# A change to a kernel

A Trainium2 kernel in raw Bass. Each change is traced through the code before it is run; then its result is given, and at the end why.

## The inputs

From the reference program:

~~~python
D_MODEL = 1024
BATCH = 1
SEQ = 2048
DEPTH = 1
DEC_BATCH = 8
DEC_SEQ = 8
PAST_LEN = 4096
PAGE_SIZE = 128
N_MIXERS = 4
W_GRP = D_MODEL // N_MIXERS
D_IN = 9 * W_GRP
LRU_HEADS = 4
LRU_HD = W_GRP // LRU_HEADS
LRU_CONV = 4
LRU_C = 8.0
SCONV_W = 3
S5_CH = 16
S5_GROUPS = W_GRP // S5_CH
S5_STATE = 64
ATT_HEADS = 4
HEAD_DIM = W_GRP // ATT_HEADS
PATTERNS = ((128, 1), (512, 4), (2048, 16))
MAX_WINDOW = 2048
Q_BLK = 128
REL_BUCKETS = 32
REL_MAX_DIST = 2048
N_GROUPS = 4
EXP_PER_GROUP = 8
N_EXPERTS = N_GROUPS * EXP_PER_GROUP
TOP_K = 2
D_EXPERT = 512
MOE_BLK = 128
EPS = 1e-6
NEG = -1e30
kernel_name = 'hybrid_parallel_groups_decode_step'
~~~

The reference program's inputs, by name, type and shape:

~~~text
x_prompt: float32 [1, 2048, 1024]
x_sample: float32 [8, 8, 1024]
c_prompt: float32 [1, 1024]
c_sample: float32 [8, 1024]
state_lru_h: float32 [1, 8, 256]
state_lru_conv: float32 [1, 8, 3, 256]
state_sconv: float32 [1, 8, 2, 256]
state_s5_re: float32 [1, 8, 16, 64]
state_s5_im: float32 [1, 8, 16, 64]
cache_win_k: float32 [1, 8, 2048, 4, 64]
cache_win_v: float32 [1, 8, 2048, 4, 64]
rel_bias: float32 [32, 4]
mod_w: float32 [1, 1024, 6144]
mod_b: float32 [1, 6144]
norm_mix: float32 [1, 1024]
norm_ffn: float32 [1, 1024]
w_in: float32 [1, 1024, 2304]
lru_conv_w: float32 [1, 4, 256]
lru_conv_b: float32 [1, 256]
lru_wa: float32 [1, 4, 64, 64]
lru_ba: float32 [1, 256]
lru_wx: float32 [1, 4, 64, 64]
lru_bx: float32 [1, 256]
lru_lambda: float32 [1, 256]
sconv_w: float32 [1, 3, 256]
s5_log_dt: float32 [1, 16]
s5_a_re: float32 [1, 16, 64]
s5_a_im: float32 [1, 16, 64]
s5_b_re: float32 [1, 16, 64, 16]
s5_b_im: float32 [1, 16, 64, 16]
s5_c_re: float32 [1, 16, 16, 64]
s5_c_im: float32 [1, 16, 16, 64]
s5_d: float32 [1, 256]
s5_glu_w: float32 [1, 256, 512]
s5_glu_b: float32 [1, 512]
q_norm: float32 [1, 64]
k_norm: float32 [1, 64]
out_norm: float32 [1, 1024]
w_out: float32 [1, 1024, 1024]
router_g_w: float32 [1, 1024, 4]
router_g_b: float32 [1, 4]
router_e_w: float32 [1, 1024, 32]
router_e_b: float32 [1, 32]
moe_w_gate: float32 [1, 32, 1024, 512]
moe_w_up: float32 [1, 32, 1024, 512]
moe_w_down: float32 [1, 32, 512, 1024]
~~~

## The kernel

This version passes the check below. Parts that the changes do not touch are left out, as marked.

~~~python
from contextlib import ExitStack
import numpy as np
import concourse.bass as bass
from concourse import mybir
F32 = mybir.dt.float32
I32 = mybir.dt.int32
ALU = mybir.AluOpType
ACT = mybir.ActivationFunctionType
AX = mybir.AxisListType
P = 128
D = 1024
KT = D // P
TP = 2048
NB, NS = 8, 8
T = TP + NB * NS
W = 256
NT = -(-T // P)
# ... lines 18 to 22 left out
NC = NCP + NB
GH = 8
# ... lines 25 to 44 left out
HB = 64
RUNB = T // 128 + 1
NBLK = 32 * RUNB + 1
LOW, HIGH = slice(0, HB), slice(HB, P)
# ... lines 49 to 66 left out
def ring_plan(schedule, tiles):
    base, n = {}, 0
    for step in schedule:
        base[step] = n
        n += tiles.get(step[0], 0)
    return base
def build(nc, A, O):
    with ExitStack() as ctx:
        sems = {}
        def S(name):
            name = AGAIN.get(name, name)
            if name not in sems:
                sems[name] = ctx.enter_context(nc.semaphore(name))
            return sems[name]
        def linker(eng, name):
            count = [0]
            def link(ins):
                count[0] += 1
                ins.then_inc(S(name), 1)
                eng.wait_ge(S(name), count[0])
            return link
        arena = ctx.enter_context(nc.sbuf_tensor("arena", [P, 53200], F32))
        top = [0]
        def take(n, at=None):
            if at is None:
                at = top[0]
                top[0] += n
            assert at + n <= 53200, (at, n)
            return arena[:, at:at + n]
        bank = [ctx.enter_context(nc.psum_tensor(f"bank{i}", [P, 512], F32)) for i in range(8)]
# ... lines 97 to 107 left out
        lg = take(NT * 36).rearrange("p (i n) -> p i n", i=NT)
        zero = lg.rearrange("p i n -> p (i n)")[:, 0:512]
        s5_at = top[0]
# ... lines 111 to 115 left out
        ff_at = top[0]
        ff = take(GH * 9 * 16).rearrange("p (g d c) -> p g d c", g=GH, d=9)
        toep = take(GH * P).rearrange("p (g m) -> p g m", g=GH)
        emat_at = top[0]
        emat = take(GH * P).rearrange("p (g m) -> p g m", g=GH)
        emat2 = take(GH * P).rearrange("p (g m) -> p g m", g=GH)
        hfin_at = top[0]
# ... lines 123 to 125 left out
        h_at = top[0]
        hT = take(KT * T).rearrange("p (k t) -> p k t", k=KT)
        w_at = top[0]
        wz = take(3 * 1024).rearrange("p (n k m) -> p n k m", n=3, k=KT)
        zst = take(2 * T).rearrange("p (n t) -> p n t", n=2)
        m_at = top[0]
        BW = 2144
        buf = [take(BW) for _ in range(9)]
        m_end = top[0]
# ... lines 135 to 137 left out
        v_at = top[0]
# ... lines 139 to 147 left out
        top[0] = s5_at + 3072
        grow = take(3072).rearrange("p (n d) -> p n d", n=3)
        ts = take(2056, s5_at + 3072)
        mw = take(48).rearrange("p (n h) -> p n h", n=12)
# ... lines 152 to 155 left out
        assert top[0] <= h_at
        top[0] = h_at
# ... lines 158 to 160 left out
        kc_at = top[0]
# ... lines 162 to 165 left out
        vc_at = top[0]
        xt = take(2 * 1024).rearrange("p (n d) -> p n d", n=2)
        x1 = take(2 * 1024).rearrange("p (n d) -> p n d", n=2)
        h2 = take(2 * 1024).rearrange("p (n d) -> p n d", n=2)
        h2T = take(2 * 1024).rearrange("p (n k t) -> p n k t", n=2, k=KT)
        vc = take(2 * 2560, vc_at).rearrange("p (n k c) -> p n k c", n=2, k=10)
        vn = take(512, vc_at + 5120).rearrange("p (b c) -> p b c", b=2)
# ... lines 173 to 178 stand in the diff
        nrow = take(1024)
        assert top[0] <= m_at
        top[0] = m_at
# ... lines 182 to 184 left out
        grow_s = take(3072, m_at).rearrange("p (n d) -> p n d", n=3)
# ... lines 186 to 189 left out
        assert top[0] <= 53200
# ... lines 191 to 193 left out
        top[0] = rt_at
        tri = take(P)
        io32 = take(32)
        oh1, oh2, em, tt, R = (take(P).rearrange("p (i e) -> p i e", i=4) for _ in range(5))
# ... lines 198 to 202 left out
        pay = take(NT * 8).bitcast(I32).rearrange("p (i k w) -> p i k w", i=NT, k=2)
        payf = take(NT * 8, top[0] - NT * 8).rearrange("p (i k w) -> p i k w", i=NT, k=2)
        slot = take(24).rearrange("p (n i k) -> p n i k", n=3, k=2)
        rowi = take(NT * 2).bitcast(I32).rearrange("p (i k) -> p i k", k=2)
# ... lines 207 to 210 left out
        assert top[0] <= kc_at
# ... lines 212 to 215 left out
        yb = take(2 * 1024, vc_at + 6144).rearrange("p (s d) -> p s d", s=2)
# ... lines 217 to 219 left out
        top[0] = s5_at
# ... lines 221 to 223 left out
        hh = take(512)
# ... lines 225 to 230 left out
        cur_at = top[0]
# ... lines 232 to 234 left out
        assert top[0] <= h_at
# ... lines 236 to 259 left out
        att_d = dram("att_d", (2, TP, 264))
# ... lines 261 to 266 left out
        def tile(i):
            return ([("qkv", i)] if i < NT else []) + ([("qkn", i - 1)] if 1 <= i <= NT else []) + ([("qkt", i - 2)] if i >= 2 else [])
        SCHEDULE = [("mod",), ("norm1",), *(("z", i, c) for c in range(3) for i in range(2)), ("modp", 0),
# ... lines 270 to 280 left out
        BLOCKS = []
        for c in range(4):
            for n in range(4 * c, 4 * c + 4):
                k0 = max(n - 1, 0)
                BLOCKS.append((0, c, slice(n * QB, (n + 1) * QB), slice(k0 * QB, (n + 1) * QB), range(k0, n + 1)))
            for r in range(4):
                BLOCKS.append((1, c, slice(r + 4 * QB * c, r + 4 * (QB * (c + 1) - 1) + 1, 4),
                               slice(r, r + 4 * (QB * (c + 1) - 1) + 1, 4), range(4 * r, 4 * r + c + 1)))
        NU = 4 * len(BLOCKS)
        def unit(u):
            pair = [("au", u), ("au", u + 1)] if u % 2 == 0 else []
            return [(f, n) for f, n in [("ao", u - 3), *pair, ("at", u - 1), ("ap", u - 2)] if 0 <= n < NU]
        VPART = ((0, 4), (4, 8), (8, 11))
        def sample(u):
            out = []
            if u in (28, 56):
                out.append(("so", u // 28 - 1))
            hf, n = divmod(u, 28)
            if hf < 2:
                for f, first in (("sS", 3), ("sV", 18)):
                    for p in range(2):
                        if 0 <= n - first - 6 * p < 3:
                            out.append((f, 2 * hf + p, n - first - 6 * p))
                if n == 13:
                    out += [("sB", hf), ("sE", hf)]
                if 15 <= n < 18:
                    out.append(("sT", hf, n - 15))
            return out
        def tiles(i, j):
            out = [[("pe", i - 1, 1), ("x", i - 1), ("m1", i + 1)],
# ... lines 311 to 314 left out
                   [("mo", i + 1)],
# ... lines 316 to 326 stand in the diff
                out.append(("pre",))
# ... lines 328 to 335 left out
        ROUTE.setdefault((NT + 1, 2), []).extend([("w1",)] + [(f, 4) for f in RSTEPS] + [("ut",)])
        FIRST_ROW = 48
        for u in range(FIRST_ROW + 8 * (NT + 4)):
            i, j = divmod(u - FIRST_ROW, 8)
            SCHEDULE += unit(u) + sample(u) + (tiles(i - 2, j) if i >= 0 else [])
        B7 = {s: n for n, s in enumerate(s for s in SCHEDULE if s[0] in ("mo", "t", "l", "rk"))}
        SCHEDULE += [("moe",)]
        def batch(b):
            return range(4 * b, min(4 * b + 4, NT))
        ZN = {s[1:]: n for n, s in enumerate(s for s in SCHEDULE if s[0] == "z")}
        TILES = {"A": 10, "s5prep": 4, "s5a": 4, "s5b": 5, "s5c": 8, "outA": 5, "outB": 5, "outC": 5, "glu": 10, "qkt": 1, "tab": 7}
        base = ring_plan(SCHEDULE, TILES)
# ... lines 348 to 367 left out
        def barrier(eng):
# ... lines 369 to 377 left out
                    eng.sem_inc(S("second_part"), 1)
# ... lines 379 to 384 stand in the diff
            for name, before, n in signals:
# ... lines 386 to 402 left out
        def _(sp):
# ... lines 404 to 469 left out
            def qkt(step, i):
                r, t0 = rows(i), i * P
# ... lines 472 to 475 left out
            def bar(step, n):
                if n == 1:
                    for q in range(3):
                        sp.wait_ge(S(f"st_k{q}"), 16 * len(range(q, NT, 3)))
                    sp.wait_ge(S("st_qkT"), 16 * NT)
# ... lines 481 to 505 left out
            def ldq(step, c):
# ... lines 507 to 509 left out
                sp.wait_ge(S("st_qkT"), 16 * min(4 * c + 4, NT))
# ... lines 511 to 517 left out
            def att_out(step, u):
                if u % 4 == 3:
# ... lines 520 to 523 left out
                    sp.dma_start(dst, ost[:, bk % 2]).then_inc(S(f"st_att{bk % 2}"), 16)
            def smp_out(step, hf):
# ... lines 526 to 537 stand in the diff
                    sp.wait_ge(S("st_smp"), 32)
                    for b in range(NB):
# ... lines 540 to 551 stand in the diff
                    sp.wait_ge(S("x1_ready"), i - 1)
                sp.dma_start(xt[0:r, i % 2], A["x"][t0:t0 + r]).then_inc(S(f"ld_xt{i % 2}"), 16)
            def sample_rows(out, c, done):
                rows_of = mod_d[1:9, c * D:(c + 1) * D]
# ... lines 556 to 567 stand in the diff
            def weights_of(e, free):
                s = e % 2
# ... lines 570 to 574 left out
            def pre(step):
                sp.wait_ge(S("att_s"), NU)
                sp.wait_ge(S("att_pv"), NU)
                weights_of(0, None)
            def stored(step):
# ... lines 580 to 584 left out
                sp.wait_ge(S("b7_free"), B7["l", NT - 1] + 1)
                weights_of(1, None)
                sp.dma_start(grow_s[0:64, 0], O["y"][TP:T]).then_inc(S("ld_fin"), 16)
                sample_rows(grow_s[0:64, 1], 5, "ld_fin")
# ... lines 589 to 595 left out
            run({"mod": mod, "modp": modp, "z": z, "wq": wq, "qkv": qkv, "qkt": qkt, "tabl": tabl, "tabs": tab, "ldq": ldq, "bar": bar,
                 "ao": att_out, "so": smp_out, "ma": row_att, "mx": row_in, "xt": row_x, "st": row_out, "grow": grows,
                 "pre": pre, "w1": stored, "moe": moe})
        @block.gpsimd
        def _(pool):
# ... lines 601 to 612 left out
            def load_xa(j):
                xa = ztile(XA, j)
                pool.dma_start(buf[5][:, 3:3 + TP], xa[:, 0:TP]).then_inc(S("ld_lru"), 16)
                pool.dma_start(buf[5][:, 3 + TP:3 + TP + 88].rearrange("p (b s) -> p b s", b=NB)[:, :, 3:11],
                               xa[:, TP:T].rearrange("p (b s) -> p b s", b=NB)).then_inc(S("ld_lru"), 16)
            def load_ga(j):
                pool.dma_start(buf[6][:, 0:T], ztile(GA, j)).then_inc(S("ld_ga"), 16)
            def gluo(step):
                pool.wait_ge(S("mx_full"), base["glu", 1] + 10)
                load_xa(0)
                load_ga(0)
            def conv(step, j):
                rows, st = slice(j * P, j * P + P), stage_a(j)
# ... lines 626 to 630 left out
                pool.dma_start(O["p_lru_conv"][rows], st[:, 9:12]).then_inc(S("st_mix"), 16)
                pool.dma_start(O["s_lru_conv"][rows], st[:, 12:36].rearrange("p (b s) -> p b s", b=NB)).then_inc(S("st_mix"), 16)
# ... lines 633 to 636 left out
            def scan(step, j):
                rows, st = slice(j * P, j * P + P), stage_a(j)
                pool.wait_ge(S("lru_h"), j + 1)
                pool.dma_start(O["p_lru_h"][rows], st[:, 0:1], allow_slow_non_contiguous=True).then_inc(S("st_mix"), 16)
                pool.dma_start(O["s_lru_h"][rows], st[:, 1:9]).then_inc(S("st_mix"), 16)
# ... lines 642 to 645 left out
            def sconv(step, j):
                rows, st = slice(j * P, j * P + P), stage_b(j)
# ... lines 648 to 650 left out
                pool.dma_start(O["p_sconv"][rows], st[:, 0:2]).then_inc(S("st_mix"), 16)
                pool.dma_start(O["s_sconv"][rows], st[:, 2:18].rearrange("p (b s) -> p b s", b=NB)).then_inc(S("st_mix"), 16)
# ... lines 653 to 655 left out
            def outA(step):
                pool.wait_ge(S("mx_full"), base["outA",] + 5)
# ... lines 658 to 674 left out
            def s5_out(step, j):
                pool.wait_ge(S("s5_y"), j + 1)
                pool.wait_ge(S("s5_fin"), j + 1)
                yb = buf[7 + j][:, 0:GH * NC].rearrange("p (g n) -> p g n", g=GH)
                yd = y5_d[j].rearrange("(g c) (s n) -> s c g n", c=SC, s=CL)
                for s in range(CL):
                    pool.dma_start(yd[s], yb[16 * s:16 * s + 16]).then_inc(S("st_y5"), 16)
# ... lines 682 to 701 left out
            def smp(step):
# ... lines 703 to 712 left out
                def values(b):
# ... lines 714 to 716 left out
                    pool.dma_start(vn[0:8, b % 2], O["v"][TP + 8 * b:TP + 8 * b + 8]).then_inc(S(f"ld_vc{b % 2}"), 16)
# ... lines 718 to 722 left out
                pool.dma_start(nrow, A["nffn"].broadcast_to([P, D])).then_inc(S("ld_rows"), 16)
# ... lines 724 to 727 left out
                for q, c in enumerate((2, 4, 3)):
                    pool.dma_start(grow[:, q], mod_d[0:1, c * D:(c + 1) * D].broadcast_to([P, D])).then_inc(S("ld_rows"), 16)
            def rinit(step):
                pool.wait_ge(S("att_pT"), NU)
                pool.wait_ge(S("att_pv"), NU)
                link(pool.memset(dflt, 0))
                link(pool.iota(dflt[:, :, 1], pattern=[[0, NBLK - 1]], base=T, channel_multiplier=1))
# ... lines 735 to 745 stand in the diff
                link(pool.affine_select(out=tri, in_=tri, compare_op=ALU.is_gt, fill=0.0, base=0, pattern=[[1, P]], channel_multiplier=-1))
                pool.sem_inc(S("route_const"), 1)
            def scatter(step, b):
                if b == 0:
                    pool.wait_ge(S("st_dflt"), 32)
# ... lines 751 to 757 stand in the diff
            def moe(step):
# ... lines 759 to 771 left out
                def add(n, s):
# ... lines 773 to 783 left out
                    pool.indirect_dma_start(out=O["y"], out_offset=bass.IndirectOffsetOnAxis(ap=sidx[:, s:s + 1], axis=0),
                                            in_=yb[:, s], in_offset=None, compute_op=ALU.add).then_inc(S("acc"), 16)
# ... lines 786 to 794 left out
                pool.wait_ge(S("st_tok"), 16 * 2 * NT)
# ... lines 796 to 812 left out
                pool.dma_start(grow_s[0:64, 2], O["y"][T + P:T + P + 64]).then_inc(S("ld_sums"), 16)
                pool.wait_ge(S("y_fin"), 1)
                pool.dma_start(O["y"][TP:T], grow_s[0:64, 2]).then_inc(S("st_fin"), 16)
# ... lines 816 to 819 left out
        def _(act):
# ... lines 821 to 825 left out
            def s5par(step):
# ... lines 827 to 831 left out
                link(act.activation(s5p[:, 13], s5p[:, 4], ACT.Exp, scale=float(CL)))
# ... lines 833 to 836 left out
            def norm1(step):
# ... lines 838 to 845 left out
                def rstd(*cs):
                    for c in cs:
                        t0, w = CHUNKS[c]
                        act.wait_ge(S("norm1_mm"), c + 1)
                        link(act.activation(rst1[:, t0:t0 + w], bank[SUMB[c]][:, 0:w], ACT.Ln, bias=eps_c, scale=1.0 / D))
                    t = slice(CHUNKS[cs[0]][0], CHUNKS[cs[-1]][0] + CHUNKS[cs[-1]][1])
                    link(act.activation(rst1[:, t], rst1[:, t], ACT.Exp, scale=-0.5))
                    act.sem_inc(S("norm1_rstd"), len(cs))
                def affine(c):
# ... lines 855 to 857 left out
                    for k in range(AFK):
                        link(act.activation(hT[:, k, t0:t0 + w], hT[:, k, t0:t0 + w], ACT.Identity,
                                            bias=modT[:, k, 0:1], scale=1.0))
# ... lines 861 to 918 left out
            def s5_out(step, j):
                for g in range(GH):
                    n = base[step] + g
# ... lines 922 to 930 left out
            def glu(step, h):
                for m in (2 * h, 2 * h + 1):
                    for c, (t0, w) in enumerate(CHUNKS):
                        n = base[step] + 5 * (m % 2) + c
# ... lines 935 to 945 left out
            def out(step):
                act.wait_ge(S("mixer_done"), done_before(step[0]))
                for c, (t0, w) in enumerate(CHUNKS):
                    n = base[step] + c
                    act.wait_ge(S("mx_full"), n + 1)
                    link(act.activation(buf[2][:, t0:t0 + w], mx(n)[:, 0:w], ACT.Ln, bias=eps_c, scale=1.0 / W))
                    act.sem_inc(S(f"mx_free{n % RB}"), 1)
                link(act.activation(buf[2][:, 0:T], buf[2][:, 0:T], ACT.Exp, scale=-0.5))
                act.sem_inc(S("out_rstd"), 1)
            def qkv(step, i):
                r, t0 = rows(i), i * P
# ... lines 957 to 966 left out
            def qkn(step, i):
                r = rows(i)
# ... lines 969 to 971 left out
            def qkt(step, i):
                r = rows(i)
                n = base[step]
# ... lines 975 to 985 left out
            def tab(step):
                for c in range(7):
                    w = min(512, L1 + L2 + L3 - 512 * c)
                    n = base[step] + c
# ... lines 990 to 999 left out
            def att_turned(step, u):
                if u % 2:
                    w = 128 * len(BLOCKS[u // 4][4])
                    act.wait_ge(S("att_pT"), u + 1)
                    if u >= 4:
                        act.wait_ge(S("att_pv"), u - 3)
# ... lines 1006 to 1011 left out
            def smp_turned(step, hf, q):
# ... lines 1013 to 1015 left out
                if q == 2:
# ... lines 1017 to 1033 stand in the diff
                for k in range(2):
                    link(act.activation(odt[:, i % 2, k, 0:r], bank[7][:, k * P:k * P + r], ACT.Copy, scale=V("out_norm", 6 + k)))
# ... lines 1036 to 1042 stand in the diff
                    act.wait_ge(S("b7_full"), B7["t", i - 2, 1] + 1)
# ... lines 1044 to 1061 stand in the diff
            def gate_exp(step, b):
# ... lines 1063 to 1076 left out
            def moe(step):
# ... lines 1078 to 1081 left out
                def silu(n):
# ... lines 1083 to 1089 left out
                    with act.Else():
                        ready()
                        act.activation(gs[LOW], bank[2][HIGH, :], ACT.Silu).then_inc(S("silu"), 1)
                def out(n, s):
# ... lines 1094 to 1097 left out
                    with act.If(entry(act, two, n) > 0):
                        ready()
                        act.copy(yb[:, s, 512:1024], bank[5][:, :]).then_inc(S("yA"), 1)
                    with act.Else():
                        ready()
                        act.copy(yb[LOW, s, 512:1024], bank[5][HIGH, :]).then_inc(S("yA"), 1)
                def scale(n, s):
# ... lines 1105 to 1107 left out
                    act.activation(fac, g2p, ACT.Identity, bias=curf[:, s, 1:2], scale=curf[:, s, 0:1]).then_inc(S("fac_ready"), 1)
                def body(it):
                    last = isinstance(it, int) and it == LAST
                    for s in range(2):
# ... lines 1112 to 1116 left out
                        scale(n, s)
# ... lines 1118 to 1129 left out
        def _(dve):
            link = linker(dve, "dve_own")
            TT, STT, TS = dve.tensor_tensor, dve.scalar_tensor_tensor, dve.tensor_scalar
            def bc(ap, w):
                return ap.unsqueeze(2).broadcast_to([ap.shape[0], ap.shape[1], w])
            def s5par(step):
# ... lines 1136 to 1142 left out
                def reduce_angle(dst, shift):
                    link(TS(dst, ang, shift, None, ALU.add))
                    link(TS(mag, dst, float(0.5 / np.pi), 12582912.0, ALU.mult, ALU.add))
                    link(TS(mag, mag, 12582912.0, None, ALU.subtract))
                    link(STT(dst, mag, -6.28125, dst, ALU.mult, ALU.add))
                    link(STT(dst, mag, float(-(2 * np.pi - 6.28125)), dst, ALU.mult, ALU.add))
# ... lines 1149 to 1445 left out
            def gluy(step):
                dve.wait_ge(S("ld_glu"), 16 * 5)
                for j in range(2):
                    y, u = buf[j][:, 0:T], buf[2 + j][:, 0:T]
                    link(STT(y, u, V("s5_d", j), y, ALU.mult, ALU.add))
# ... lines 1451 to 1458 left out
            def out(step):
                row = {"outAn": 0, "outBn": 2, "outCn": 4}[step[0]]
                dve.wait_ge(S("out_rstd"), OUTN[step[0][:-1]])
                for j in range(2):
                    o = buf[OUTS[step[0][3]][j]][:, 0:T]
                    link(STT(o, o, V("out_norm", row + j), buf[2][:, 0:T], ALU.mult, ALU.mult))
                dve.sem_inc(S("out_normed"), 1)
                dve.sem_inc(S("mixer_done"), 1)
            def qkv(step, i):
                r = rows(i)
# ... lines 1469 to 1476 left out
            def qkn(step, i):
                r = rows(i)
# ... lines 1479 to 1489 left out
            def att_max(step, u):
# ... lines 1491 to 1495 left out
                if u % 4 == 0 and u >= 8:
                    dve.wait_ge(S(f"st_att{(u // 4) % 2}"), 16 * (u // 8))
                if u >= 4:
                    dve.wait_ge(S("att_pT"), u - 3)
                dve.wait_ge(S("att_s"), u + 1)
                m = ost[:, (u // 4) % 2, u % 4, 64:65]
                link(dve.tensor_tensor_reduce(out=ssb[:, u % 4, 0:w], in0=bank[u % 2][:, 0:w], in1=tab[:, tab.shape[1] - w:],
                                              scale=1.0, scalar=-3e38, op0=ALU.add, op1=ALU.max, accum_out=m))
                link(TS(nmax[:, u % 4:u % 4 + 1], m, -1.0, None, ALU.mult))
                dve.sem_inc(S("att_max"), 1)
            def att_turned(step, u):
                if u % 2 == 0:
                    w = 128 * len(BLOCKS[u // 4][4])
                    dve.wait_ge(S("att_pT"), u + 1)
                    if u >= 4:
                        dve.wait_ge(S("att_pv"), u - 3)
                    link(dve.tensor_copy(pt[:, u % 4, 0:w], bank[2 + u % 2][:, 0:w]))
                    dve.sem_inc(S("att_ptV"), 1)
            def att_out(step, u):
                if u % 4 == 3:
                    bk = u // 4
                    dve.wait_ge(S("att_pv"), u + 1)
                    link(dve.tensor_copy(ost[:, bk % 2, :, 0:64], bank[4][:, 0:256].rearrange("p (h c) -> p h c", h=4)))
                    dve.sem_inc(S("att_o"), 1)
            def smp(step):
                dve.wait_ge(S("ld_q4"), 16)
                link(dve.memset(qb, 0.0))
                for hp in range(2):
                    for hx in range(2):
                        rr = slice(64 * hx, 64 * hx + 64)
                        link(dve.tensor_copy(qb[rr, :, hp, 8 * (2 * hp + hx):8 * (2 * hp + hx) + 8],
                                             qkT[rr, hp, TP:T].rearrange("p (b s) -> p b s", b=NB)))
# ... lines 1528 to 1543 left out
            def smp_out(step, hf):
# ... lines 1545 to 1549 left out
                    dve.wait_ge(S("st_smp"), 16)
                link(dve.tensor_reduce(so, sov.rearrange("p (h c) -> p c h", h=4), AX.X, ALU.add))
# ... lines 1552 to 1564 stand in the diff
                mm_, d1, d2 = (mw[:, n] for n in (1, 2, 3))
                link(TT(mm_, m[:, 0, :, 64], m[:, 1, :, 64], ALU.max))
                link(TT(d1, m[:, 0, :, 64], mm_, ALU.subtract))
# ... lines 1568 to 1581 stand in the diff
                    link(dve.reciprocal(den, den))
# ... lines 1583 to 1590 left out
                ss = mw[0:r, 9, 0:1]
                link(dve.tensor_tensor_reduce(out=osq[0:r], in0=o, in1=o, scale=1.0, scalar=0.0, op0=ALU.mult, op1=ALU.add, accum_out=ss))
# ... lines 1593 to 1599 stand in the diff
                link(dve.reciprocal(ss, ss))
# ... lines 1601 to 1633 stand in the diff
                link(dve.tensor_reduce(top_[:, 0:n], src, AX.X, ALU.max))
                link(TT(tmp, src, bc(top_[:, 0:n], w), ALU.is_equal))
                link(TT(tmp, tmp, iota, ALU.mult))
                link(dve.tensor_reduce(mn[:, 0:n], tmp, AX.X, ALU.min))
                link(TT(dst, iota, bc(mn[:, 0:n], w), ALU.is_equal))
            def route_group(step, b):
                n, i0 = len(batch(b)), 4 * b
                if b == 0:
                    dve.wait_ge(S("route_const"), 1)
                    link(dve.tensor_copy(io32, io_i[:, 0:32]))
                    link(dve.tensor_copy(nP, io_i[:, 32:33]))
                    link(TS(cbase, io32, 64.0, float(RUNB * P), ALU.add, ALU.mult))
# ... lines 1646 to 1653 stand in the diff
                first_max(o4, g, m1, x4, n, 4)
                link(TT(x4, g, bc(m1[:, 0:n], 4), ALU.subtract))
# ... lines 1656 to 1658 left out
            def route_first(step, b):
                n = len(batch(b))
                first_max(oh1[:, 0:n], em[:, 0:n], m1, tt[:, 0:n], n, 32)
                link(STT(em[:, 0:n], oh1[:, 0:n], -2e30, em[:, 0:n], ALU.mult, ALU.add))
            def route_second(step, b):
# ... lines 1664 to 1672 stand in the diff
                n, i0 = len(batch(b)), 4 * b
                dve.wait_ge(S("rt_e"), b + 1)
                g, p, x = gp[:, 0:n], p1[:, 0:n], dif[:, 0:n]
                link(dve.tensor_reduce(g, gx[:, 0:n], AX.X, ALU.add))
                link(dve.reciprocal(g, g))
# ... lines 1678 to 1686 stand in the diff
                dve.wait_ge(S("rt_mm"), b + 1)
                for i in range(n):
                    link(TT(R[:, i], rk[:, 0, i], cnt, ALU.add))
                    link(TT(cnt, cnt, rk[:, 1, i], ALU.add))
                for k, oh in enumerate((oh1, oh2)):
# ... lines 1692 to 1697 left out
                link(STT(p, c, -float(P), s, ALU.mult, ALU.add))
                link(STT(rowi[:, i0:i0 + n].rearrange("p i k -> p (i k)"), p, float(NBLK), c, ALU.mult, ALU.add))
                dve.sem_inc(S("dest_ready"), 1)
            def units(step):
# ... lines 1702 to 1710 left out
                link(STT(ohu, starts, nP, le, ALU.is_le, ALU.subtract))
# ... lines 1712 to 1716 left out
                link(STT(rem, b, -float(MOEB), cn, ALU.mult, ALU.add))
                link(STT(q8[:, 0:1], ex, float(RUNB), b, ALU.mult, ALU.add))
# ... lines 1719 to 1725 left out
                link(STT(q8[:, 3:4], fl, -2.0, exc, ALU.mult, ALU.add))
# ... lines 1727 to 1731 left out
                link(TS(fl[0:1], fl[0:1], 12582912.0, None, ALU.subtract))
# ... lines 1733 to 1743 stand in the diff
                    dve.tensor_copy(xgT[:, s, 0:4], bank[0][:, :].rearrange("p (k t) -> p k t", k=4)).then_inc(S("xtV"), 1)
                def hidden(n):
# ... lines 1746 to 1750 left out
                    with dve.If(entry(dve, two, n) > 0):
                        ready()
                        TT(hh, gs, bank[3][:, :], ALU.mult).then_inc(S("h_ready2"), 1)
                    with dve.Else():
                        ready()
                        TT(hh[LOW], gs[LOW], bank[3][LOW, :], ALU.mult).then_inc(S("h_ready2"), 1)
# ... lines 1757 to 1760 left out
                def out(n, s):
                    def scaled(rr):
# ... lines 1763 to 1766 left out
                        TT(yb[rr, s, 0:512], bank[4][rr, :], fac[rr, 0:512], ALU.mult).then_inc(S("yH"), 1)
                        dve.wait_ge(S("yA"), n + 1)
                        TT(yb[rr, s, 512:1024], yb[rr, s, 512:1024], fac[rr, 512:1024], ALU.mult).then_inc(S("yV"), 1)
# ... lines 1770 to 1789 left out
                link(TT(grow_s[0:64, 2], grow_s[0:64, 2], grow_s[0:64, 1], ALU.mult))
                link(TT(grow_s[0:64, 2], grow_s[0:64, 2], grow_s[0:64, 0], ALU.add))
                dve.sem_inc(S("y_fin"), 1)
            run({"modp": modp, "s5par": s5par, "norm1": norm1, "Ac": conv, "Ap": lru, "As": scan, "B": sconv, "s5tab": s5tab,
                 "s5prep": s5prep, "s5a": s5_in, "s5b": s5_turn, "gluy": gluy, "gluo": gluo, "outAn": out, "outBn": out, "outCn": out,
                 "qkv": qkv, "qkn": qkn, "bar": barrier(dve),
                 "au": att_max, "at": att_turned, "ao": att_out, "smp": smp, "sB": smp_max, "so": smp_out, "growv": grows,
# ... lines 1797 to 1799 left out
        def _(pe):
# ... lines 1801 to 1938 left out
            def qkv(step, i):
                r, t0 = rows(i), i * P
# ... lines 1941 to 1952 left out
            def qkt(step, i):
                r = rows(i)
                n = base[step]
# ... lines 1956 to 1960 left out
            def tab(step):
                pe.wait_ge(S("ld_tab"), 32)
                for c in range(7):
                    w = min(512, L1 + L2 + L3 - 512 * c)
                    n = base[step] + c
                    mx_take(pe, n)
                    mm(mx(n)[0:4, 0:w], rbx[0:33], tabc[0:33, 512 * c:512 * c + w], start=True, stop=True).then_inc(S("mx_full"), 1)
            def att_scores(step, u):
# ... lines 1969 to 1975 left out
                mm(bank[u % 2][:, 0:128 * len(vt)], qkT[rr, h // 2, q], qkT[rr, 2 + h // 2, k], start=True, stop=True).then_inc(S("att_s"), 1)
# ... lines 1977 to 1984 left out
            def att_pv(step, u):
# ... lines 1986 to 1991 left out
                for c, t in enumerate(vt):
                    ins = mm(bank[4][:, 64 * h:64 * h + 64], pt[:, u % 4, c * P:(c + 1) * P], v[:, t, 64 * h:64 * h + 64],
                             start=(c == 0), stop=(c == len(vt) - 1))
                ins.then_inc(S("att_pv"), 1)
            def smp_scores(step, pair, c):
# ... lines 1997 to 2002 left out
                if hf and p == 0:
                    pe.wait_ge(S("smp_pt"), 3)
                    if c == 2:
                        pe.wait_ge(S("smp_o"), 1)
# ... lines 2007 to 2011 left out
                if c == 2:
                    for hp in range(2):
                        for b, rr in two:
                            ins = mm(bank[7][rr, 256:264], qb[:, b, hp, :], qkT[:, 2 + hp, TP + 8 * b:TP + 8 * b + 8],
# ... lines 2016 to 2025 left out
            def smp_pv(step, pair, part):
# ... lines 2027 to 2032 left out
                for c in range(*VPART[part]):
                    for b, rr in two:
                        if c < 10:
                            mm(bank[7][rr, 0:256], spt[:, c, rr], vc[:, b % 2, c, :], start=(c == 0), stop=False, tile_position=(0, rr.start))
                        else:
# ... lines 2038 to 2044 stand in the diff
                else:
                    pe.wait_ge(S("smp_o"), 2)
                for k in range(2):
# ... lines 2048 to 2054 stand in the diff
                    if i:
                        pe.wait_ge(S("prj_free"), 2 * i - 1 + q)
# ... lines 2057 to 2061 left out
                    l = mixl[:, i % 2, k, 0:r] if k < 6 else odt[:, i % 2, k - 6, 0:r]
                    ins = mm(bank[5 + q][0:r], l, wo[:, k, 512 * q:512 * q + 512], start=(k == 0), stop=(k == KT - 1))
# ... lines 2064 to 2070 stand in the diff
                    kk = 4 * q + k
# ... lines 2072 to 2078 stand in the diff
                    mm(bank[7][0:r, 0:36], h2T[:, i % 2, k, 0:r], rw[:, k, :], start=(k == 0), stop=False)
# ... lines 2080 to 2088 left out
            def units(step):
                pe.wait_ge(S("ut_ready"), 1)
                pe.wait_ge(S("prj_free"), 2 * NT)
                pe.transpose(bank[6][0:8, 0:P], q8, ident).then_inc(S("ut_mm"), 1)
            def moe(step):
# ... lines 2094 to 2106 left out
                def choose(f, n, s, names):
                    own, t, w = entry(pe, used, n), entry(pe, two, n), entry(pe, par, n)
                    with pe.If(own > 0):
# ... lines 2110 to 2121 left out
                def up(n, s, w, full):
# ... lines 2123 to 2135 left out
                    for k in range(KT):
                        gate = mm(bank[2][HIGH, :], xgT[:, s, k, LOW], wg[w][:, k, :], start=(k == 0), stop=(k == KT - 1), tile_position=(0, HB))
                        rise = mm(bank[3][LOW, :], xgT[:, s, k, LOW], wu[w][:, k, :], start=(k == 0), stop=(k == KT - 1), tile_position=(0, 0))
                    gate.then_inc(S("g_mm"), 1)
                    rise.then_inc(S("u_mm"), 1)
                def hturn(n):
                    hq = hh.rearrange("p (q k) -> p k q", k=4)
# ... lines 2143 to 2148 left out
                def down(n, s, w, full):
# ... lines 2150 to 2159 left out
                    else:
                        for k in range(4):
                            mm(bank[4][LOW, :], hhT[:, k, LOW], wd[w][:, k, 0:512], start=(k == 0), stop=(k == 3), tile_position=(0, 0))
                            ins = mm(bank[5][HIGH, :], hhT[:, k, LOW], wd[w][:, k, 512:1024], start=(k == 0), stop=(k == 3), tile_position=(0, HB))
# ... lines 2164 to 2198 left out
        add = np.where(n > 0, np.log(np.maximum(n, 1)), NEG)
        out.append(np.concatenate([oh, add[None]], axis=0))
# ... lines 2201 to 2286 left out
~~~

## The check

Each version is built for the chip and then run in the instruction-level simulator with its race detector on. The run must end, and the outputs must be finite and agree with the reference within bounds. A version can fail by a data race, a semaphore race, a deadlock, NaN or inf, wrong values, a read of memory that it has not written, or a refusal by the build. The simulator fills memory that was never written with NaN and refuses most reads of bytes that still belong to an earlier tile.

## Change 1, to the kernel above

~~~diff
--- before.py
+++ after.py
@@ -173,6 +173,7 @@
         spp = take(1288, vc_at + 5632)
         sov = take(256, vc_at + 6920)
         spt = take(11 * P).rearrange("p (n m) -> p n m", n=11)
+        shift_s = take(1024, top[0] - 11 * P)
         rw = take(288).rearrange("p (k n) -> p k n", k=KT)
         rb = take(36)
         osq = take(256)
@@ -316,11 +317,13 @@
                    [("t", i - 1, 0)],
                    [("t", i - 1, 1)]][j]
             out = [("p", i, j // 4, j % 4)] + out
-            if (i, j) in ((-1, 4), (9, 0)):
-                out.append(("grow", int(i > 0)))
-            out = [s for s in out if s[0] == "grow" or 0 <= s[1] < NT]
-            if (i, j) in ((-1, 4), (10, 2)):
-                out.append(("growv", int(i > 0)))
+            out = [s for s in out if 0 <= s[1] < NT]
+            if (i, j) == (-1, 4):
+                out.append(("growv", 0))
+            if (i, j) == (-1, 5):
+                out.append(("grow", 1))
+            if (i, j) == (0, 0):
+                out.append(("growv", 1))
             if (i, j) == (7, 0):
                 out.append(("rinit",))
             if (i, j) == (9, 5):
@@ -379,6 +382,13 @@
             return f
         def rows(i):
             return min(P, T - i * P)
+        OWN = 1
+        def row_at(i):
+            return TP if i == OWN else P * (i - (i > OWN))
+        def merged(i):
+            return i + 1 - (i > OWN)
+        def row_count(i):
+            return T - TP if i == OWN else P
         def entry(eng, row, n, lo=0, hi=1):
             return eng.value_load(row[0:1, bass.ds(n, 1)], min_val=lo, max_val=hi)
         def skipped(eng, signals):
@@ -526,12 +536,12 @@
                 sp.wait_ge(S("smp_o"), hf + 1)
                 sp.dma_start(smp_d[4 * hf:4 * hf + 4].rearrange("b h s c -> (b h s) c"), so).then_inc(S("st_smp"), 16)
             def row_att(step, i):
-                t0 = i * P
+                t0 = row_at(i)
                 if i >= 2:
                     sp.wait_ge(S("mrg_o"), i - 1)
-                if i < NT - 1:
+                if i != OWN:
                     for q in range(2):
-                        sp.wait_ge(S(f"st_att{q}"), 64 * (i // 4 + 1))
+                        sp.wait_ge(S(f"st_att{q}"), 64 * (t0 // 512 + 1))
                     sp.dma_start(ma[:, i % 2].rearrange("p q h c -> p q (h c)"),
                                  att_d[:, t0:t0 + P].rearrange("q t c -> t q c")).then_inc(S(f"ld_ma{i % 2}"), 16)
                 else:
@@ -540,12 +550,12 @@
                         sp.dma_start(od[8 * b:8 * b + 8, i % 2].rearrange("p (h c) -> p h c", h=4),
                                      smp_d[b].rearrange("h s c -> s h c")).then_inc(S("ld_od"), 16)
             def row_in(step, i):
-                r, t0 = rows(i), i * P
+                r, t0 = row_count(i), row_at(i)
                 if i >= 2:
                     sp.wait_ge(S("prj_mm"), 2 * (i - 1))
                 sp.dma_start(mixl[:, i % 2, :, 0:r], mix_d[:, :, t0:t0 + r].rearrange("k p t -> p k t")).then_inc(S(f"ld_mix{i % 2}"), 16)
             def row_x(step, i):
-                r, t0 = rows(i), i * P
+                r, t0 = row_count(i), row_at(i)
                 if i < 2:
                     sp.wait_ge(S("smp_o"), 2)
                 else:
@@ -556,12 +566,11 @@
                 sp.dma_start(out, rows_of.unsqueeze(1).broadcast_to([NB, NS, D])).then_inc(S(done), 16)
             def grows(step, own):
                 if own:
-                    sp.wait_ge(S("att_s"), NU)
-                    sp.wait_ge(S("att_pv"), NU)
-                    for q, c in enumerate((2, 4, 3)):
-                        sample_rows(grow_s[0:64, q], c, "ld_rows_s")
+                    sp.wait_ge(S("smp_o"), 2)
+                    for rows_to, c in ((x1[0:64, OWN], 2), (h2[0:64, OWN], 4), (shift_s[0:64], 3)):
+                        sample_rows(rows_to, c, "ld_rows_s")
             def row_out(step, i):
-                r, t0 = rows(i), i * P
+                r, t0 = row_count(i), row_at(i)
                 sp.wait_ge(S("h2_ready"), i + 1)
                 sp.dma_start(O["y"][t0:t0 + r], x1[0:r, i % 2]).then_inc(S(f"st_x1{i % 2}"), 16)
                 sp.dma_start(h2_d[t0:t0 + r], h2[0:r, i % 2]).then_inc(S(f"st_h2{i % 2}"), 16)
@@ -735,11 +744,12 @@
                 pool.dma_start(tok_v[:, 0:NBLK - 1, :], dflt).then_inc(S("st_dflt"), 16)
                 pool.dma_start(tok_v[:, NBLK - 1:NBLK, :], dflt[:, 0:1, :]).then_inc(S("st_dflt"), 16)
                 link(pool.memset(pay, 0))
-                for w in range(2):
-                    for k in range(2):
-                        link(pool.iota(pay[:, :, k, w], pattern=[[P, NT]], base=0, channel_multiplier=1))
                 for k in range(2):
-                    link(pool.iota(pay[:, NT - 1:NT, k, 1], pattern=[[0, 1]], base=T + P, channel_multiplier=1))
+                    for w in range(2):
+                        link(pool.iota(pay[:, 0:1, k, w], pattern=[[0, 1]], base=0, channel_multiplier=1))
+                        link(pool.iota(pay[:, 2:NT, k, w], pattern=[[P, NT - 2]], base=P, channel_multiplier=1))
+                    link(pool.iota(pay[:, OWN:OWN + 1, k, 0], pattern=[[0, 1]], base=TP, channel_multiplier=1))
+                    link(pool.iota(pay[:, OWN:OWN + 1, k, 1], pattern=[[0, 1]], base=T + P, channel_multiplier=1))
                 link(pool.iota(io_i[:, 0:32], pattern=[[1, 32]], base=-64, channel_multiplier=0))
                 link(pool.iota(io_i[:, 32:33], pattern=[[0, 1]], base=0, channel_multiplier=1))
                 link(pool.memset(tri, 1.0))
@@ -751,7 +761,7 @@
                 pool.wait_ge(S("pay_ready"), b + 1)
                 pool.wait_ge(S("dest_ready"), b + 1)
                 for i in batch(b):
-                    r = rows(i)
+                    r = row_count(i)
                     for k in range(2):
                         pool.indirect_dma_start(out=tok_d, out_offset=bass.IndirectOffsetOnAxis(ap=rowi[0:r, i, k:k + 1], axis=0),
                                                 in_=pay[0:r, i, k], in_offset=None).then_inc(S("st_tok"), 16)
@@ -1017,17 +1027,17 @@
                     link(act.copy(spt[0:8, 10], bank[7][0:8, 2 * P:3 * P]))
                 act.sem_inc(S("smp_pt"), 1)
             def mrg_exp(step, i):
-                if i < NT - 1:
-                    act.wait_ge(S("mrg_d"), i + 1)
+                if i != OWN:
+                    act.wait_ge(S("mrg_d"), merged(i))
                     link(act.activation(mw[:, 4:6], mw[:, 2:4], ACT.Exp))
                     act.sem_inc(S("mrg_e"), 1)
             def mrg_sqrt(step, i):
-                r = rows(i)
+                r = row_count(i)
                 act.wait_ge(S("mrg_ss"), i + 1)
                 link(act.activation(mw[0:r, 9, 0:1], mw[0:r, 9, 0:1], ACT.Sqrt))
                 act.sem_inc(S("mrg_sqrt"), 1)
             def mrg_turned(step, i):
-                r = rows(i)
+                r = row_count(i)
                 act.wait_ge(S("b7_full"), B7[step] + 1)
                 if i >= 2:
                     act.wait_ge(S("prj_mm"), 2 * (i - 1))
@@ -1036,7 +1046,7 @@
                 act.sem_inc(S("b7_free"), 1)
                 act.sem_inc(S("odT_ready"), 1)
             def x1_squares(step, i):
-                r = rows(i)
+                r = row_count(i)
                 act.wait_ge(S("x1_ready"), i + 1)
                 if i >= 2:
                     act.wait_ge(S(f"st_h2{i % 2}"), 16 * (i // 2))
@@ -1044,18 +1054,18 @@
                 link(act.activation(h2[0:r, i % 2], x1[0:r, i % 2], ACT.Square, accum_out=mw[0:r, 10, 0:1]))
                 act.sem_inc(S("x1_ss"), 1)
             def x1_sqrt(step, i):
-                r = rows(i)
+                r = row_count(i)
                 act.wait_ge(S("x1_var"), i + 1)
                 link(act.activation(mw[0:r, 10, 0:1], mw[0:r, 10, 0:1], ACT.Sqrt))
                 act.sem_inc(S("x1_sqrt"), 1)
             def h2_turned(step, i, q):
-                r = rows(i)
+                r = row_count(i)
                 act.wait_ge(S("b7_full"), B7[step] + 1)
                 link(act.copy(h2T[:, i % 2, 4 * q:4 * q + 4, 0:r], bank[7][:, :].rearrange("p (k t) -> p k t", k=4)[:, :, 0:r]))
                 act.sem_inc(S("b7_free"), 1)
                 act.sem_inc(S("h2T_ready"), 1)
             def logits(step, i):
-                r = rows(i)
+                r = row_count(i)
                 act.wait_ge(S("b7_full"), B7[step] + 1)
                 link(act.copy(lg[0:r, i], bank[7][0:r, 0:36]))
                 act.sem_inc(S("b7_free"), 1)
@@ -1552,13 +1562,14 @@
                 link(TS(so, so, sst[:, 3:4], None, ALU.mult))
                 dve.sem_inc(S("smp_o"), 1)
             def grows(step, own):
-                g, r = (grow_s, 64) if own else (grow, P)
-                dve.wait_ge(S("ld_rows"), 16 * 4)
                 if own:
                     dve.wait_ge(S("ld_rows_s"), 16 * 3)
-                link(STT(g[0:r, 1], g[0:r, 1], 1.0, nrow[0:r], ALU.add, ALU.mult))
+                    link(STT(nrow[0:64], h2[0:64, OWN], 1.0, nrow[0:64], ALU.add, ALU.mult))
+                else:
+                    dve.wait_ge(S("ld_rows"), 16 * 4)
+                    link(STT(grow[:, 1], grow[:, 1], 1.0, nrow, ALU.add, ALU.mult))
             def mrg_max(step, i):
-                if i == NT - 1:
+                if i == OWN:
                     return
                 dve.wait_ge(S(f"ld_ma{i % 2}"), 16 * (i // 2 + 1))
                 m = ma[:, i % 2]
@@ -1568,14 +1579,14 @@
                 link(TT(d2, m[:, 1, :, 64], mm_, ALU.subtract))
                 dve.sem_inc(S("mrg_d"), 1)
             def mrg_sum(step, i):
-                r = rows(i)
+                r = row_count(i)
                 o = od[0:r, i % 2]
                 if i >= 2:
                     dve.wait_ge(S("b7_full"), B7["mo", i - 2] + 1)
-                if i < NT - 1:
+                if i != OWN:
                     m = ma[:, i % 2]
                     e1, e2, den, w1, w2 = (mw[:, n] for n in (4, 5, 6, 7, 8))
-                    dve.wait_ge(S("mrg_e"), i + 1)
+                    dve.wait_ge(S("mrg_e"), merged(i))
                     link(TT(w1, e1, m[:, 0, :, 65], ALU.mult))
                     link(TT(w2, e2, m[:, 1, :, 65], ALU.mult))
                     link(TT(den, w1, w2, ALU.add))
@@ -1593,7 +1604,7 @@
                 link(TS(ss, ss, 1.0 / W, EPS, ALU.mult, ALU.add))
                 dve.sem_inc(S("mrg_ss"), 1)
             def mrg_norm(step, i):
-                r = rows(i)
+                r = row_count(i)
                 o = od[0:r, i % 2]
                 ss = mw[0:r, 9, 0:1]
                 dve.wait_ge(S("mrg_sqrt"), i + 1)
@@ -1601,33 +1612,33 @@
                 link(TS(o, o, ss, None, ALU.mult))
                 dve.sem_inc(S("mrg_o"), 1)
             def prj_gate(step, i, q):
-                r = rows(i)
-                g = grow_s if i == NT - 1 else grow
+                r = row_count(i)
                 if q == 0 and i >= 2:
                     dve.wait_ge(S(f"st_x1{i % 2}"), 16 * (i // 2))
                 c = slice(512 * q, 512 * q + 512)
                 dve.wait_ge(S("prj_mm"), 2 * i + q + 1)
-                link(TT(x1[0:r, i % 2, c], bank[5 + q][0:r], g[0:r, 0, c], ALU.mult))
+                gate = x1[0:r, i % 2, c] if i == OWN else grow[:, 0, c]
+                link(TT(x1[0:r, i % 2, c], bank[5 + q][0:r], gate, ALU.mult))
                 dve.sem_inc(S("prj_free"), 1)
             def x1_sum(step, i):
-                r = rows(i)
+                r = row_count(i)
                 dve.wait_ge(S(f"ld_xt{i % 2}"), 16 * (i // 2 + 1))
                 link(TT(x1[0:r, i % 2], x1[0:r, i % 2], xt[0:r, i % 2], ALU.add))
                 dve.sem_inc(S("x1_ready"), 1)
             def x1_var(step, i):
-                ss = mw[0:rows(i), 10, 0:1]
+                ss = mw[0:row_count(i), 10, 0:1]
                 dve.wait_ge(S("x1_ss"), i + 1)
                 link(TS(ss, ss, 1.0 / D, EPS, ALU.mult, ALU.add))
                 dve.sem_inc(S("x1_var"), 1)
             def x1_norm(step, i):
-                r = rows(i)
-                g = grow_s if i == NT - 1 else grow
+                r = row_count(i)
+                scale, shift = (nrow[0:r], shift_s[0:r]) if i == OWN else (grow[:, 1], grow[:, 2])
                 ss = mw[0:r, 10, 0:1]
                 dve.wait_ge(S("x1_sqrt"), i + 1)
                 link(dve.reciprocal(ss, ss))
                 h = h2[0:r, i % 2]
-                link(STT(h, x1[0:r, i % 2], ss, g[0:r, 1], ALU.mult, ALU.mult))
-                link(TT(h, h, g[0:r, 2], ALU.add))
+                link(STT(h, x1[0:r, i % 2], ss, scale, ALU.mult, ALU.mult))
+                link(TT(h, h, shift, ALU.add))
                 dve.sem_inc(S("h2_ready"), 1)
             def first_max(dst, src, top_, tmp, n, w):
                 iota = io32[:, 0:w].unsqueeze(1).broadcast_to([P, n, w])
@@ -1646,8 +1657,8 @@
                     link(dve.tensor_copy(cnt, cbase))
                     link(dve.memset(q8, 0.0))
                     link(dve.memset(ones32, 1.0))
-                if b == 4:
-                    link(dve.memset(lg[64:128, NT - 1], 0.0))
+                if b == 0:
+                    link(dve.memset(lg[64:128, OWN], 0.0))
                 dve.wait_ge(S("b7_free"), B7["l", batch(b)[-1]] + 1)
                 g, e = lg[:, i0:i0 + n, 0:4], lg[:, i0:i0 + n, 4:36]
                 o4, x4, p4, E = one4[:, 0:n], gx[:, 0:n], pen[:, 0:n], em[:, 0:n]
@@ -1664,9 +1675,9 @@
                 n = len(batch(b))
                 first_max(oh2[:, 0:n], em[:, 0:n], m2, tt[:, 0:n], n, 32)
                 link(TT(dif[:, 0:n], m2[:, 0:n], m1[:, 0:n], ALU.subtract))
-                if b == 4:
-                    link(dve.memset(oh1[64:128, 0:1], 0.0))
-                    link(dve.memset(oh2[64:128, 0:1], 0.0))
+                if b == 0:
+                    link(dve.memset(oh1[64:128, OWN:OWN + 1], 0.0))
+                    link(dve.memset(oh2[64:128, OWN:OWN + 1], 0.0))
                 link(TT(em[:, 0:n], oh1[:, 0:n], oh2[:, 0:n], ALU.add))
                 dve.sem_inc(S("rt_oh"), 1)
             def route_gates(step, b):
@@ -1678,9 +1689,9 @@
                 link(TS(p, x, 1.0, None, ALU.add))
                 link(dve.reciprocal(p, p))
                 link(TT(p, p, g, ALU.mult))
-                w = 3 if b == 4 else 2
-                link(dve.tensor_copy(payf[:, i0:i0 + n, 0, w], p))
-                link(TT(payf[:, i0:i0 + n, 1, w], p, x, ALU.mult))
+                for a, z, w in ((0, 1, 2), (1, 2, 3), (2, 4, 2)) if b == 0 else ((0, n, 2),):
+                    link(dve.tensor_copy(payf[:, i0 + a:i0 + z, 0, w], p[:, a:z]))
+                    link(TT(payf[:, i0 + a:i0 + z, 1, w], p[:, a:z], x[:, a:z], ALU.mult))
                 dve.sem_inc(S("pay_ready"), 1)
             def route_slots(step, b):
                 n, i0 = len(batch(b)), 4 * b
@@ -1733,11 +1744,11 @@
                 link(TS(nadd, fl[0:1], 32.0, None, ALU.mult))
                 link(TS(fl[0:1], fl[0:1], float(LAST), None, ALU.min))
                 link(TS(ngat, fl[0:1], 16.0, 32.0, ALU.mult, ALU.add))
-                link(dve.memset(hh[HIGH], 0.0))
-                link(dve.memset(yb[HIGH], 0.0))
                 dve.wait_ge(S("ut_mm"), 1)
                 link(dve.tensor_copy(tabi[0:8], bank[6][0:8, 0:P]))
                 dve.sem_inc(S("route_done"), 1)
+                link(dve.memset(hh[HIGH], 0.0))
+                link(dve.memset(yb[HIGH], 0.0))
             def moe(step):
                 def xt_half(n, s):
                     dve.wait_ge(S("xT_mm"), n * 2 + 1)
@@ -2038,7 +2049,7 @@
                             mm(bank[7][rr, 0:256], spt[0:8, 10, rr], vn[0:8, b % 2], start=False, stop=True,
                                tile_position=(0, rr.start)).then_inc(S("smp_pv"), 1)
             def mrg_turn(step, i):
-                r = rows(i)
+                r = row_count(i)
                 pe.wait_ge(S("mrg_o"), i + 1)
                 if B7[step]:
                     pe.wait_ge(S("b7_free"), B7[step])
@@ -2048,7 +2059,7 @@
                     ins = pe.transpose(bank[7][:, k * P:k * P + r], od[0:r, i % 2, k * P:(k + 1) * P], ident[0:r, 0:r])
                 ins.then_inc(S("b7_full"), 1)
             def prj(step, i, q, part):
-                r = rows(i)
+                r = row_count(i)
                 if part == 0:
                     if q == 0:
                         pe.wait_ge(S(f"ld_mix{i % 2}"), 16 * (i // 2 + 1))
@@ -2064,7 +2075,7 @@
                 if part == 3:
                     ins.then_inc(S("prj_mm"), 1)
             def h2_turn(step, i, q):
-                r = rows(i)
+                r = row_count(i)
                 pe.wait_ge(S("h2_ready"), i + 1)
                 pe.wait_ge(S("b7_free"), B7[step])
                 for k in range(4):
@@ -2072,7 +2083,7 @@
                     ins = pe.transpose(bank[7][:, k * P:k * P + r], h2[0:r, i % 2, kk * P:(kk + 1) * P], ident[0:r, 0:r])
                 ins.then_inc(S("b7_full"), 1)
             def logits(step, i):
-                r = rows(i)
+                r = row_count(i)
                 pe.wait_ge(S("b7_free"), B7[step])
                 pe.wait_ge(S("h2T_ready"), 2 * i + 2)
                 for k in range(KT):
~~~

### Trace

1. Hunks in the diff's order.
   - `shift_s` is placed on the first 1024 floats of `spt`.
   - `tiles` moves `grow` 1 to (-1,5) and `growv` 1 to (0,0).
   - `OWN = 1`, `row_at`, `merged` and `row_count` appear, so the 64 sample rows become tile 1 instead of tile 16.
   - `row_att`, `row_in`, `row_x` and `row_out` take the new row starts and counts; the `st_att` wait uses `t0 // 512`.
   - SP `grows` loads into `x1[0:64, 1]`, `h2[0:64, 1]` and `shift_s` after `smp_o` reaches 2, in place of the `att_s` and `att_pv` waits.
   - Pool: the iotas on `pay` and the scatter row count.
   - ACT: `mrg_exp` counts with `merged(i)`; the rest use `row_count`.
   - DVE: `grows`, the merge steps, `prj_gate`, `x1_norm`, the routing memsets, the gate words, and the order of two memsets in `units`.
   - PE: row counts only.

2. Constants. T = 2048 + 64 = 2112 and NT = 17. `row_at` gives 0 for tile 0, 2048 for tile 1, 128 for tile 2 and 1920 for tile 16. `row_count(1)` is 64 and every other is 128. All 2112 rows are covered once.

3. Do the `st_att` waits count right? BLOCKS holds 8 blocks per c, 4 on each parity, so 64 per chunk of 512 rows. Tile 0 waits for 64. Tile 5 has t0 = 512 and waits for 128. Tile 16 has t0 = 1920 and waits for 256, the full total of 16 blocks x 16. The counts fit the row starts.

4. Are the new targets free when SP fills them? From `vc_at`, `x1` slot 1 is floats 3072 to 4096, inside `vc`. `h2` slot 1 is 5120 to 6144, over `vn` and the start of `spp`. `shift_s` lies on `spt`. The PE reads `vc`, `vn` and `spt` in `smp_pv`. The wait `sp.wait_ge(S("smp_o"), 2)` follows the DVE reduction of `sov` for the second half; the lines that tie it to `smp_pv` are partly left out. `row_x` already uses that same wait before overwriting part of `vc`. No fault shows here.

5. Is anything read before it is loaded? `sample_rows` adds 16 for each of three calls, and DVE waits `ld_rows_s` for 48 at (0,0). `growv` 0 at (-1,4) read the plain `nrow` and waited for `ld_rows`; it comes earlier in the DVE order and is linked. `growv` 1 then rewrites `nrow[0:64]` from `h2[0:64, 1]`. ACT writes `h2` slot 1 in `x1_squares(1)` only after `x1_ready` reaches 2, which DVE raises later than `growv` 1. `prj_gate(1)` multiplies each half of `x1` slot 1 in place with equal input and output addresses, one PSUM input and one SBUF input. Those operands are allowed for VectorE. SP's `so` step at u = 56 precedes `grow` at u = 61, so its wait can be met.

6. Do the removed attention waits matter? They protected `grow_s` at `m_at`. The new targets are in the `vc_at` area, and `grow_s` is next filled in `stored`, after `pre` has waited for `att_s` and `att_pv`. That removal leaves no hole in the printed lines.

7. Now the merge counters with tile 1 skipped. `mrg_max` returns at i == OWN before `dve.sem_inc(S("mrg_d"), 1)`. `merged` gives 1 for tile 0, 2 for tile 2, 3 for tile 3 and 16 for tile 16. `mrg_d` and `mrg_e` are thus compensated. `mrg_o` is raised for every tile, so the uncompensated waits on it hold.

8. Is `ld_ma{i % 2}` compensated too? The increment is on the `ma` load only, in the branch `if i != OWN:`. The else branch, printed whole, waits for `st_smp` and issues DMAs that end in `.then_inc(S("ld_od"), 16)`. Tile 1 therefore adds nothing to `ld_ma1`.
   - Tile 0: `ld_ma0` becomes 16; the wait is 16 * (0 + 1) = 16.
   - Tile 2: `ld_ma0` becomes 32; the wait is 32.
   - Tile 3: the first load on slot 1, so `ld_ma1` becomes 16. The unchanged line `dve.wait_ge(S(f"ld_ma{i % 2}"), 16 * (i // 2 + 1))` asks for 16 * 2 = 32.
   In the version before, the tile without a load was 16, the last on slot 0, so no later wait missed it.

9. Can a later load supply the missing 16? The next on slot 1 is tile 5. `row_att(5)` first runs `sp.wait_ge(S("mrg_o"), i - 1)`, that is 4. `mrg_o` reaches 4 only at `mrg_norm` of tile 3, which stands behind `mrg_max(3)` in the in-order DVE stream. SP waits for DVE and DVE waits for SP. Even without that cycle, the loads of tiles 3, 5, ..., 15 total 7 * 16 = 112, while tile 15 asks for 128. The stall is certain.

10. Does `ld_mix1` or `ld_xt1` have the same gap? `row_in` and `row_x` load for every tile, tile 1 included, so tile 3's 32 is met. `st_x1` and `st_h2` are stored for every tile too.

11. Routing places, briefly. `pay` word 0 is 0 + p for tile 0, 2048 + p for tile 1 and 128 + p for tile 2, matching `row_at`. Tile 1's word 1 is T + P + p. The gates go to word 3 for tile 1 alone through the slices (0,1,2), (1,2,3), (2,4,2). `lg[64:128, OWN]` is zeroed in batch 0, and those partitions are not written by `logits(1)` with 64 rows. In `units` the two memsets now follow `route_done`; whether `moe` users rely on it is in lines left out. The routing of batch 0 is not completed, since batch 0 needs the logits of tile 3.

12. Weighing. The early placement of tile 1 looks sound up to tile 2: memory, rows and most counters agree. The `ld_ma1` count is one load short at tile 3 on every schedule, and tile 5's load, which could fill it, waits for tile 3. No earlier certain race or unwritten read was found. The forecast is a hang, with DVE stopped in `mrg_max(3)` and SP no later than `row_att(5)`.

Verdict before the run: it deadlocks (chance of passing: 3 in 100).

### Result

The version deadlocked.

~~~text
DeadlockException: Deadlock detected!
simulate(): machine quiescent with 9 timeline(s) still parked — deadlock:
  Core 0: DVE waits for SP, SP waits for DVE.
  The program has branches, so an instruction said to be still to come may never run.
  Core 0: DVE is stuck at I-8107 (TensorTensor, kernel.py:1577): ld_ma1 (Sem199) is 16 and must be >= 32. SP I-425 (DMACopy, kernel.py:545) would add 16, but comes 10 instructions after I-406, where SP is stuck; 5 more instructions would add to it.
  Core 0: SP is stuck at I-406 (DMACopy, kernel.py:534): glu_gelu (Sem154) is 19 and must be >= 20. DVE I-8151 (EventSemaphore, just before kernel.py:1512) would add 1, but comes 24 instructions after I-8107, where DVE is stuck; 12 more instructions would add to it.
  Core 0: PE is stuck at I-13035 (EventSemaphore, just before kernel.py:2004): hs_ready (Sem157) is 40 and must be >= 41. DVE I-8118 (EventSemaphore, just before kernel.py:1631) would add 1, but comes 6 instructions after I-8107, where DVE is stuck; 23 more instructions would add to it.
  Core 0: PL is stuck at I-1367 (EventSemaphore, just before kernel.py:742): glu_y (Sem155) is 82 and must be >= 128. PE I-13045 (Matmult, kernel.py:1994) would add 1, but comes 9 instructions after I-13035, where PE is stuck; 45 more instructions would add to it.
  Core 0: ACT is stuck at I-3868 (Activation, kernel.p
~~~

## Trying a fix

Step 8 found this fault. The message's DVE line at `mrg_max`, with `ld_ma1` at 16 and at least 32 required, is tile 3 after its only load; SP I-425 is the later load. The other printed stops trace back to DVE. The message is cut at ACT.

~~~diff
--- before.py
+++ after.py
@@ -1572,5 +1572,5 @@
                 if i == OWN:
                     return
-                dve.wait_ge(S(f"ld_ma{i % 2}"), 16 * (i // 2 + 1))
+                dve.wait_ge(S(f"ld_ma{i % 2}"), 16 * (i // 2 + 1 - (i > OWN and i % 2 == OWN % 2)))
                 m = ma[:, i % 2]
                 mm_, d1, d2 = (mw[:, n] for n in (1, 2, 3))
~~~

Slot 1 now asks for 16 at tile 3, 32 at tile 5 and 112 at tile 15, exactly its seven loads; slot 0 keeps its counts. Each later load still waits for `mrg_o` of the slot's previous user, so no increment runs early. No space changes. The risk is a second fault behind the stall, in the routing of tile 1 or the left-out lines around `ld_od`; the printed counts there look sound. Chance of passing: 84 in 100.

The patched version passed the check.

The run confirms that the patched version ends, free of reported races, with outputs within bounds; it was not run on a chip. The patch cures the fault: the wait now counts only loads that are issued, on both slots. It adds no order and gives up no part of the change. The printed lines show no other wait with this slip. The risks named around `ld_od` and the routing did not materialise in the check.

## Why change 1 failed

A wait must not exceed the increments that can precede it. In the passing kernel the tile without a load was 16, the last on slot 0, and `mrg_max` returned for it, so no later wait counted it. A chip would hang too, since the Trainium skill's page on debugging hangs lists unsatisfiable semaphore waits as a cause.

The trace in hindsight. The verdict before the run was right. Steps 8 and 9 decided it, and both hold.

The message confirms the seven loads of step 9: one done, the one named, and "5 more instructions would add to it". It shows SP parked before `row_att(5)`, within the bound "no later than" of step 12. The cycle that the run met therefore closes before the `mrg_o` wait of step 9: SP stands at kernel.py:534, the store of `ost` in `att_out`, and waits for a count that DVE would raise only after `mrg_max(3)`.

Steps 4 and 11 left doubts resting on left-out lines: the order of `smp_pv` before the loads into `x1`, `h2` and `shift_s`, and the memsets after `route_done`. The patched version carries those same lines, so the simulator accepts them; it was not run on a chip.

To carry over. When a reordering moves a tile that skips a load from last place to an earlier one, recount every wait on that load's semaphore per buffer slot, not only the counters whose increments the step itself skips.
